# A change to a kernel

A Trainium2 kernel in Tile. Each change is traced through the code before it is run; then its result is given, and at the end why.

## The inputs

From the reference program:

~~~python
D_MODEL = 1024
BATCH = 1
SEQ = 512
DEPTH = 1
MEM_LEN = 256
POOL_WINDOWS = (2, 4, 8, 16)
POOL_GROUPS = 4
POOL_GROUP_DIM = D_MODEL // 8
POOL_DIM = POOL_GROUPS * POOL_GROUP_DIM
MLA_HEADS = 8
QK_NOPE_DIM = 128
QK_ROPE_DIM = 64
V_HEAD_DIM = 128
Q_LORA_RANK = 384
KV_LORA_RANK = 256
MLA_V_DIM = MLA_HEADS * V_HEAD_DIM
ROPE_THETA = 10000.0
Q_BLOCK = 128
XATTN_HEADS = 4
XATTN_HEAD_DIM = 128
XATTN_DIM = XATTN_HEADS * XATTN_HEAD_DIM
N_BRANCHES = 3
IN_SPLIT_SIZES = (POOL_DIM, Q_LORA_RANK, KV_LORA_RANK, QK_ROPE_DIM, XATTN_DIM, N_BRANCHES * D_MODEL)
D_IN = sum(IN_SPLIT_SIZES)
N_GROUPS = 4
EXPERTS_PER_GROUP = 8
N_EXPERTS = N_GROUPS * EXPERTS_PER_GROUP
TOP_K = 2
D_EXPERT = D_MODEL // 4
MOE_BLOCK = 128
RMS_EPS = 1e-6
NEG_INF = -1e30
kernel_name = "hybrid_pool_mla_memxattn_hmoe"
~~~

The reference program's inputs, by name, type and shape:

~~~text
x: float32 [1, 512, 1024]
mem: float32 [1, 256, 1024]
positions: int32 [1, 512]
mix_norm_g: float32 [1, 1024]
w_in: float32 [1, 1024, 4800]
gate_b: float32 [1, 3, 1024]
q_norm_g: float32 [1, 384]
w_uq: float32 [1, 384, 1536]
kv_norm_g: float32 [1, 256]
w_uk: float32 [1, 256, 1024]
w_uv: float32 [1, 256, 1024]
pool_w: float32 [1, 4, 128, 128]
pool_scale: float32 [1, 512]
mem_norm_g: float32 [1, 1024]
w_mem_kv: float32 [1, 1024, 1024]
w_br_pool: float32 [1, 512, 1024]
w_br_mla: float32 [1, 1024, 1024]
w_br_mem: float32 [1, 512, 1024]
w_out: float32 [1, 1024, 1024]
ffn_norm_g: float32 [1, 1024]
w_router_group: float32 [1, 1024, 4]
b_router_group: float32 [1, 4]
w_router_expert: float32 [1, 1024, 32]
b_router_expert: float32 [1, 32]
w_gate_e: float32 [1, 32, 1024, 256]
w_up_e: float32 [1, 32, 1024, 256]
w_down_e: float32 [1, 32, 256, 1024]
final_norm_g: float32 [1024]
~~~

## The kernel

This version passes the check below. Parts that the changes do not touch are left out, as marked.

~~~python
from contextlib import ExitStack
import numpy as np
import concourse.bass as bass
import concourse.tile as tile
from concourse import mybir
from concourse._compat import with_exitstack
F32 = mybir.dt.float32
F32R = mybir.dt.float32r
BF16 = mybir.dt.bfloat16
I32 = mybir.dt.int32
AF = mybir.ActivationFunctionType
OP = mybir.AluOpType
AX = mybir.AxisListType.X
PSUM = bass.MemoryType.PSUM
DRAM = bass.MemoryType.DRAM
T = 512
D = 1024
MEM = 256
KD = 8
HEADS = 8
XHEADS = 4
WINDOWS = (2, 4, 8, 16)
NG = 4
EPG = 8
NE = 32
DE = 256
CAP = 64
EPS = 1e-6
NEG = -1e30
C_IDENT, C_ONES, C_IOTA1, C_TOKS, C_IO4, C_IO32 = 0, 128, 256, 320, 448, 452
C_TOKID, C_TILE, C_INVF, C_SGN, C_CNT, C_END = 484, 488, 492, 493, 494, 558
B_IDENT, B_ONES, B_MASK, B_TRI = 0, 128, 256, 384
P_MIX, P_MEM, P_Q, P_KV, P_PS, P_GB, P_FFN, P_END = 0, 8, 16, 19, 21, 25, 49, 57
@with_exitstack
def trunk_and_moe(ctx, tc, a, out):
    nc = tc.nc
    v, s, g, pe = nc.vector, nc.scalar, nc.gpsimd, nc.tensor
    def pool(name, **kw):
        return tc.tile_pool(name=name, bufs=1, reuse_waits="tile", **kw)
    opened = []
    class Scope:
        def __init__(self, name, **kw):
            self.cm = pool(name, **kw)
            self.p = self.cm.__enter__()
            opened.append(self)
        def close(self):
            self.cm.__exit__(None, None, None)
            opened.remove(self)
    cst = Scope("cst").p
# ... lines 50 to 53 left out
    UA = UAs.p
    ACs = Scope("ac")
    AC = ACs.p
    UBs = Scope("ub")
    UB = UBs.p
# ... lines 59 to 62 left out
    PA = PAs.p
    n = [0]
    def nm(b):
        n[0] += 1
        return f"{b}{n[0]}"
    def at(dt=F32, shape=(128, 512)):
        return UA.tile(list(shape), dt, tag="u", name=nm("u"), bufs=8)
    def bt(dt=F32, shape=(128, 512)):
        return UB.tile(list(shape), dt, tag="u", name=nm("u"), bufs=5)
    def wt(tag, dt=F32R):
        return G2.tile([128, 1024], dt, tag=tag, name=nm(tag), bufs=3)
    def box():
        c = [W0.tile([128, 2, T], F32R, tag="e0", name=nm("box"), bufs=6) for _ in range(6)]
        return [x[:, i] for x in c for i in range(2)]
    def act(dt=F32):
        return AC.tile([128, 512], dt, tag="a", name=nm("a"), bufs=8)
    def gt(dt=F32, shape=(128, 512)):
        return G1.tile(list(shape), dt, tag="g", name=nm("g"), bufs=36)
    def mt(dt=F32, shape=(128, 512)):
        return G2.tile(list(shape), dt, tag="m", name=nm("m"), bufs=6)
    def rt(dt=F32, shape=(128, 1024)):
        return UA.tile(list(shape), dt, tag="r", name=nm("r"), bufs=3)
    def bank(p, tag, bufs, shape=(128, 512)):
        return p.tile(list(shape), F32, tag=tag, name=nm(tag), bufs=bufs)
    def mmb():
        return bank(PA, "mm", 4)
    K = cst.tile([128, C_END], F32, name="K")
    PR = cst.tile([128, P_END], F32, name="PR")
    KB = cst.tile([128, 512], BF16, name="KB")
    ident = K[:, C_IDENT:C_IDENT + 128]
    ones = K[:, C_ONES:C_ONES + 128]
    eps = cst.tile([128, 1], F32, name="eps")
    wr = cst.tile([128, KD, 36], F32, name="wr")
    brb = cst.tile([128, 36], F32, name="brb")
    sync = nc.sync
    def sub_lo(lo, x, hi, eng):
        eng.tensor_tensor(lo, x, hi.bitcast(F32), op=OP.subtract)
    def split(hi, lo, x, eng=None, scale=None):
        if scale is None:
            s.copy(hi, x)
            sub_lo(lo, x, hi, eng or v)
        else:
            s.activation(hi, x, AF.Copy, scale=scale)
            v.scalar_tensor_tensor(lo, x, scale, hi.bitcast(F32), op0=OP.mult, op1=OP.subtract)
    def rsqrt(dst, ms, inv):
        s.activation(dst, ms, AF.Sqrt, bias=eps[:, 0:1], scale=inv)
        v.reciprocal(dst, dst)
    GORDER = [(1, d) for d in range(KD)] + [(2, 0)] + [(0, d) for d in range(KD)] + [(2, d) for d in range(1, KD)]
# ... lines 111 to 126 left out
    LD = 3
    class Stream:
        raw, done, at = {}, {}, 0
        nload = nsplit = 0
        def cuts(self, c, cols):
            return (slice(0, 256), slice(256, cols)) if c == 0 else (slice(0, cols),)
        def load(self, upto):
            while self.nload < min(upto, len(chunks)):
                name, i, cols = chunks[self.nload]
                r = rt()
                for cs in self.cuts(self.nload, cols):
                    sync.dma_start(r[:, cs], a[name][i][:, cs])
                self.raw[self.nload] = r
                self.nload += 1
        def split(self, upto):
            while self.nsplit < min(upto, len(chunks)):
                c = self.nsplit
                self.load(c + 1)
                cols = chunks[c][2]
                r = self.raw.pop(c)
                hi, lo = wt("wh"), wt("wl")
                name = chunks[c][0]
                on_v = name == "w_o" or c < 2
                for cs in self.cuts(c, cols):
                    s.copy(hi[:, cs], r[:, cs])
                    sub_lo(lo[:, cs], r[:, cs], hi[:, cs], v if on_v else g)
                self.done[c] = (hi, lo)
                self.nsplit += 1
        def use(self, name, i, ahead=2):
            c = self.at
            assert chunks[c][:2] == (name, i), (chunks[c], name, i)
            self.at += 1
            self.split(c + 1 + ahead)
            self.load(self.nsplit + LD)
            return self.done.pop(c)
    WS = Stream()
    def mm3(ps, terms, start=True, stop=True):
        m = len(terms)
        for i, (lh, ll, rh, rl) in enumerate(terms):
            pe.matmul(ps, lhsT=lh, rhs=rh, start=start and i == 0, stop=False)
            pe.matmul(ps, lhsT=lh, rhs=rl, start=False, stop=False)
        for i, (lh, ll, rh, rl) in enumerate(terms):
            pe.matmul(ps, lhsT=ll, rhs=rh, start=False, stop=stop and i == m - 1)
    def kterms(w, rhs, n=KD, base=0):
        return [(w[0][:, (base + k) * 128:(base + k + 1) * 128], w[1][:, (base + k) * 128:(base + k + 1) * 128], rhs[k][0], rhs[k][1])
                for k in range(n)]
    late = []
    def defer(n, f):
        late.append([n, f])
    def tick():
        for e in late:
            e[0] -= 1
        for e in [e for e in late if e[0] <= 0]:
            late.remove(e)
            e[1]()
    order = tc.manual_schedule()
    order.__enter__()
    sync.dma_start(PR, a["params"])
    g.memset(eps, EPS)
    s.activation(brb[:, 0:1], eps, AF.Sqrt)
    wz = gt(BF16, (128, 512))
    v.memset(wz, 0.0)
    ps = mmb()
# ... lines 190 to 195 left out
    for k in range(KD):
        xrs.append(mt() if k < 6 else gt())
        sync.dma_start(xrs[k], a["xT"][:, k])
        if k == 0:
            WS.load(1)
        def square():
            sq, x = sqo.pop(0)
            s.activation(sq, x, AF.Square)
        xr = xrs[k]
        h, l = (xbox[2 * k], xbox[2 * k + 1]) if k < 6 else (bt(F32R), bt(F32R))
        gk = PR[:, P_MIX + k:P_MIX + k + 1]
        split(h, l, xr, scale=gk)
        if k == 0:
            WS.split(1)
        xs.append((h, l))
        sq = gt()
        if k % 2:
            sqo.append((sq, xr))
        else:
            g.tensor_tensor(sq, xr, xr, op=OP.mult)
        sqs.append(sq)
    WS.load(2)
    for sq in sqs[2::2]:
        g.tensor_tensor(sqs[0], sqs[0], sq, op=OP.add)
    WS.split(2)
    while sqo:
        square()
    sync.dma_start(K, a["consts"])
    acc = sqs[1]
    for sq in sqs[3::2] + sqs[:1]:
        v.tensor_tensor(acc, acc, sq, op=OP.add)
    rx = gt()
    def unit(name, i, rhs):
        w = WS.use(name, i)
        ps = mmb()
        mm3(ps, kterms(w, rhs))
        tick()
        return ps
    def inproj(c):
        return unit("w_in", c, xs)
    def scaled(ps, alloc, eng=None):
        z = alloc()
        v.tensor_tensor(z, ps, rx, op=OP.mult)
        return z
    def squared(z):
        q = gt()
        s.activation(q, z, AF.Square)
        return q
    def latent_norm(sq):
        ps = mmb()
        for i, q in enumerate(sq):
            pe.matmul(ps, lhsT=ones, rhs=q, start=i == 0, stop=i == len(sq) - 1)
        r = gt()
        rsqrt(r, ps, 1.0 / (128 * len(sq)))
        return r
    def latent_end(z, r, gcol, res):
        v.scalar_tensor_tensor(z, z, PR[:, gcol:gcol + 1], r, op0=OP.mult, op1=OP.mult)
        h, l = gt(F32R), gt(F32R)
        split(h, l, z, g)
        res.append((h, l))
    ms = []
    macc = [None]
    yd = dram.tile([2 * T, D], F32, name="yd")
    def clear_yd():
        z = gt()
        g.memset(z, 0.0)
        for i in range(2 * T // 128):
            for j in range(2):
                sync.dma_start(yd[i * 128:(i + 1) * 128, j * 512:(j + 1) * 512], z)
    def mem_prep(k2):
        mr = mrs[k2]
        h, l = at(F32R, (128, 2, MEM)), at(F32R, (128, 2, MEM))
        for j in range(2):
            split(h[:, j], l[:, j], mr[:, j], scale=PR[:, P_MEM + 2 * k2 + j:P_MEM + 2 * k2 + j + 1])
            ms.append((h[:, j], l[:, j]))
        sq = gt()
        s.activation(sq, mr.rearrange("p a b -> p (a b)"), AF.Square)
        if macc[0] is None:
            macc[0] = sq
        else:
            v.tensor_tensor(macc[0], macc[0], sq, op=OP.add)
    mrs = []
    for k2 in range(4):
        mrs.append(gt(F32, (128, 2, MEM)))
    p0 = inproj(0)
    for k2 in range(4):
        sync.dma_start(mrs[k2], a["memT"][:, 2 * k2:2 * k2 + 2])
    pwr = gt()
    sync.dma_start(pwr, a["pool_w"])
    p1 = inproj(1)
    ps = mmb()
    pe.matmul(ps, lhsT=ones, rhs=acc, start=True, stop=True)
    rsqrt(rx, ps, 1.0 / D)
    sync.dma_start(wr, a["w_r"])
    v.tensor_tensor(wr, wr, PR[:, P_FFN:P_FFN + KD].unsqueeze(2).broadcast_to([128, KD, 36]), op=OP.mult)
    sync.dma_start(brb, a["b_r"].broadcast_to([128, 36]))
    kb, pos, ang = gt(), gt(I32), gt()
    sync.dma_start(kb, a["consts_b"])
    sync.dma_start(pos, a["positions"].broadcast_to([128, T]))
    s.copy(KB, kb)
    v.tensor_copy(ang, pos)
    v.tensor_scalar(ang, ang, K[:, C_INVF:C_INVF + 1], None, op0=OP.mult)
    ckv, cq = [], []
    p2 = inproj(2)
    zk = [scaled(p0, gt), scaled(p1, gt)]
    sk = [squared(z) for z in zk]
    p3 = inproj(3)
    mem_prep(0)
    zq = [scaled(p2, gt)]
    sq_ = [squared(zq[0])]
    p4 = inproj(4)
    mem_prep(1)
    zq.append(scaled(p3, gt))
    sq_.append(squared(zq[1]))
    rk = latent_norm(sk)
    p5 = inproj(5)
    zq.append(scaled(p4, gt))
    sq_.append(squared(zq[2]))
    for i in range(2):
        latent_end(zk[i], rk, P_KV + i, ckv)
    clear_yd()
    yp = [None] * 4
    pw = gt(F32R), gt(F32R)
    split(*pw, pwr, g)
    kr = None
    rm = gt()
    rmp = cst.tile([128, 2], F32, name="rmp")
    for gi, w in enumerate(WINDOWS):
        pu = inproj(6 + gi)
        if gi == 0:
            kr = scaled(p5, gt)
            rq = latent_norm(sq_)
            mem_prep(2)
        if gi == 1:
            mem_prep(3)
            v.tensor_tensor(macc[0][:, :MEM], macc[0][:, :MEM], macc[0][:, MEM:], op=OP.add)
        u = scaled(pu, mt)
        if gi == 3:
            st = mmb()
# ... lines 335 to 351 left out
        v.scalar_tensor_tensor(cur, cur, 1.0 / w, u, op0=OP.mult, op1=OP.subtract)
        h, l = gt(F32R), gt(F32R)
        defer(2, lambda h=h, l=l, cur=cur: split(h, l, cur, g))
        def mix(gi=gi, h=h, l=l):
            ps = mmb()
            sl = slice(gi * 128, (gi + 1) * 128)
            mm3(ps, [(pw[0][:, sl], pw[1][:, sl], h, l)])
            yh, yl = gt(F32R), gt(F32R)
            split(yh, yl, ps, scale=PR[:, P_PS + gi:P_PS + gi + 1])
            yp[gi] = (yh, yl)
        defer(5, mix)
# ... lines 363 to 365 left out
    def softmax(S, w):
        st4 = cst.tile([128, 4], F32, tag="st4", name=nm("st4"), bufs=6)
        v.reduce_max(st4[:, 0:1], S[:, :w], axis=AX, negate=True)
        P = mt()
        s.activation(P[:, :w], S[:, :w], AF.Exp, bias=st4[:, 0:1], accum_out=st4[:, 1:2])
        def finish():
            v.reciprocal(st4[:, 2:3], st4[:, 1:2])
            v.tensor_scalar(P[:, :w], P[:, :w], st4[:, 2:3], None, op0=OP.mult)
        return P, finish
    def ptile():
        return UB.tile([128, 1664], F32R, tag="pt", name=nm("pt"), bufs=2)
    gates = [[None] * KD for _ in range(3)]
    gext = []
    def gate_alloc(b, d):
        if b == 1:
            return act()
        if b == 0:
            return at()
        if d == 0:
            return bt()
        if d <= 5:
            return gt()
        if not gext:
            gext.append(ptile())
        return gext[0][:, (d - 6) * 512:(d - 5) * 512].bitcast(F32)
    sig = []
    def gate_units():
        for b, d in GORDER:
            w = WS.use("w_in", 14 + b * 8 + d)
            ps = mmb()
            tm = kterms(w, xs)
            for k, (lh, ll, rh, rl) in enumerate(tm):
                pe.matmul(ps, lhsT=lh, rhs=rh, start=k == 0, stop=False)
                pe.matmul(ps, lhsT=lh, rhs=rl, start=False, stop=False)
                if k == 5:
                    yield
            for k, (lh, ll, rh, rl) in enumerate(tm):
                pe.matmul(ps, lhsT=ll, rhs=rh, start=False, stop=k == KD - 1)
            t = gate_alloc(b, d)
            v.tensor_tensor(t, ps, rx, op=OP.mult)
            gates[b][d] = t
            c = P_GB + b * 8 + d
            f = (lambda t=t, c=c: s.activation(t, t, AF.Sigmoid, bias=PR[:, c:c + 1]))
            if sig is not None and mem_busy[0]:
                sig.append(f)
            else:
                f()
            yield
    mem_busy = [False]
    GU = gate_units()
    def fill():
        next(GU, None)
        tick()
    km = []
    for h_ in range(XHEADS):
# ... lines 421 to 427 left out
        v.tensor_tensor(t[:, :MEM], ps[:, :MEM], rm[:, :MEM], op=OP.mult)
        kk = gt(F32R)
        split(kk[:, :MEM], kk[:, MEM:], t[:, :MEM])
        km.append(kk)
    vps = [mmb(), mmb()]
    for c in range(4):
# ... lines 434 to 436 left out
        for j in range(2):
            js = slice(j * 128, (j + 1) * 128)
            mm3(vps[j], [(ms[2 * c + i][0][:, js], ms[2 * c + i][1][:, js], w[0][:, i * 512:(i + 1) * 512], w[1][:, i * 512:(i + 1) * 512])
                         for i in range(2)], start=c == 0, stop=c == 3)
    vm = []
    for j in range(2):
        h, l = gt(F32R), gt(F32R)
        split(h, l, vps[j], scale=rmp[:, j:j + 1])
        vm.append((h, l))
    mem_busy[0] = True
    xq = []
    for h_ in range(XHEADS):
        z = scaled(inproj(10 + h_), mt)
        h, l = at(F32R), at(F32R)
        split(h, l, z, scale=128.0 ** -0.5)
        xq.append((h, l))
    ym = []
    for h_ in range(XHEADS):
# ... lines 455 to 457 left out
        for i in range(4):
            S = bank(PA, "s", 2)
            qs = slice(i * 128, (i + 1) * 128)
            mm3(S[:, :MEM], [(qh[:, qs], ql[:, qs], km[h_][:, :MEM], km[h_][:, MEM:])])
            P, fin = softmax(S, MEM)
            Ps.append(P)
# ... lines 464 to 466 left out
        for i in range(4):
            qs = slice(i * 128, (i + 1) * 128)
            tp = bank(PA, "tp", 2, (128, 4, 128))
            for j in range(2):
                pe.transpose(tp[:, j], Ps[i][:, j * 128:(j + 1) * 128], ident)
            dh = ph[:, :1024].rearrange("p (j q) -> p j q", j=2)[:, :, qs]
            dl = pl[:, :1024].rearrange("p (j q) -> p j q", j=2)[:, :, qs]
            split(dh, dl, tp[:, 0:2])
            if i % 2:
                fill()
# ... lines 477 to 484 left out
    TWO_PI = 2.0 * np.pi
    c1 = 6.28125
    c2 = 2029.0 / 2 ** 20
    c3 = float(TWO_PI - c1 - c2)
    MAGIC = 12582912.0
    PI_LO = 3.1415925
    def table(quarter):
        t, m = gt(), mt()
        v.tensor_scalar(m, ang, 1.0 / TWO_PI, 0.25 * quarter, op0=OP.mult, op1=OP.add)
        v.tensor_scalar(m, m, MAGIC, -MAGIC, op0=OP.add, op1=OP.add)
        v.scalar_tensor_tensor(t, m, -c1, ang, op0=OP.mult, op1=OP.add)
        v.scalar_tensor_tensor(t, m, -c2, t, op0=OP.mult, op1=OP.add)
        v.scalar_tensor_tensor(t, m, -c3, t, op0=OP.mult, op1=OP.add)
        v.tensor_scalar(t, t, float(np.pi / 2) * quarter, PI_LO, op0=OP.add, op1=OP.min)
        v.tensor_scalar(t, t, -PI_LO, None, op0=OP.max)
        return t
    def swap(src):
        b = mt()
        for q in range(4):
            o = (q ^ 1) * 32
            s.copy(b[q * 32:(q + 1) * 32], src[o:o + 32])
        return b
# ... lines 507 to 517 left out
    K2, kl = gt(F32R), gt(F32R)
# ... lines 519 to 528 left out
    def proj_r(p):
# ... lines 530 to 537 left out
        def rest():
            A, B = Q2[p]
            s.activation(A[0:64], x[0:64], AF.Copy, scale=scale)
            s.activation(B[64:128], x[64:128], AF.Copy, scale=scale)
            v.scalar_tensor_tensor(A[64:128], x[0:64], scale, A[0:64].bitcast(F32), op0=OP.mult, op1=OP.subtract)
            v.scalar_tensor_tensor(B[0:64], x[64:128], scale, B[64:128].bitcast(F32), op0=OP.mult, op1=OP.subtract)
        defer(3, rest)
    part = gates[0]
    for d in range(KD):
        w = WS.use("w_bpm", d)
        res = []
        for j, y in enumerate((yp, ym)):
            ps = mmb()
            mm3(ps, kterms(w, y, 4, 4 * j))
# ... lines 552 to 560 left out
    W = {}
    def sizes(e):
        if e % 6 < 5:
            return tuple((c, 2) for c in range(0, 12, 2))
        return tuple((c, 2) for c in range(0, 6, 2)) + tuple((c, 1) for c in range(6, 12))
    def piece(e, c, n_):
        if e % 6 < 4:
            p, q, b = (W0, "e0", 6) if e % 6 == 0 else (W1, "e1", 18)
            return p.tile([128, 2, T], F32, tag=q, name=nm("e"), bufs=b)
        if n_ == 1:
            return mt().unsqueeze(1)
        t = wt("wl", F32) if e % 6 == 5 else wt("wh", F32) if 2 <= c < 8 else rt()
        return t.rearrange("p (a b) -> p a b", b=T)
    def load_expert(e, lo=0, hi=12):
        if e >= NE:
            return
        if lo == 0:
            W[e] = [None] * 12
        for c, n_ in sizes(e):
            if lo <= c < hi:
                t = piece(e, c, n_)
                sync.dma_start(t, a["w_e"][e, :, c * T:(c + n_) * T].rearrange("p (k f) -> p k f", f=T))
                W[e][c:c + n_] = [t[:, j] for j in range(n_)]
    def proj_v(p, half, w):
        if half == 0:
            V[p] = []
        ps = mmb().rearrange("p (a b) -> p a b", a=2)
        for i in range(2):
            ts_ = slice((2 * half + i) * 128, (2 * half + i + 1) * 128)
            mm3(ps[:, i], [(ckv[k][0][:, ts_], ckv[k][1][:, ts_], w[0][:, k * 256:(k + 1) * 256], w[1][:, k * 256:(k + 1) * 256])
                           for k in range(2)])
        if p % 2:
            h, l = bt(F32R), bt(F32R)
        else:
            h, l = hbox[8 + 2 * half], hbox[9 + 2 * half]
        h, l = (e.rearrange("p (a b) -> p a b", a=2) for e in (h, l))
        split(h, l, ps)
        V[p] += [(h[:, 0], l[:, 0]), (h[:, 1], l[:, 1])]
    def proj_q(h_, part):
        if part == 0:
            QK[h_] = [WS.use("w_qk", h_, 1 if h_ % 2 else 2), mmb()]
        w, ps = QK[h_][:2]
        mm3(ps, kterms(w, cq, 3)[part:part + 1], start=part == 0, stop=part == 2)
        if part == 2:
            qh, ql = hbox[4 * (h_ % 2)], hbox[4 * (h_ % 2) + 1]
            split(qh, ql, ps, scale=scale)
            QK[h_] = [qh, ql, w]
    def proj_k(h_):
        w = QK[h_].pop()
        ps = mmb()
        mm3(ps, kterms(w, ckv, 2, 3))
        kh, kl_ = hbox[4 * (h_ % 2) + 2], hbox[4 * (h_ % 2) + 3]
        split(kh, kl_, ps)
        QK[h_] += [kh, kl_]
    def scores(h_, i):
        qh, ql, kh, kl_ = QK[h_]
        A = Q2[h_ // 2][h_ % 2]
        rb = slice((h_ % 2) * 64, (h_ % 2) * 64 + 64)
        w = (i + 1) * 128
        qs = slice(i * 128, w)
        S = bank(PA, "s", 2)
        mm3(S[:, :w], [(qh[:, qs], ql[:, qs], kh[:, :w], kl_[:, :w])], stop=False)
        pe.matmul(S[:, :w], lhsT=A[:, qs], rhs=K2[:, :w], start=False, stop=False)
        pe.matmul(S[:, :w], lhsT=A[rb, qs], rhs=kl[rb, :w], start=False, stop=False)
        pe.matmul(S[:, i * 128:w], lhsT=KB[:, 0:128], rhs=KB[:, B_MASK:B_MASK + 128], start=False, stop=True)
        P, fin = softmax(S, w)
        PT[h_, i] = P
        defer(1, fin)
    def trans(h_, i):
        P = PT.pop((h_, i))
        if i == 3:
            PT[h_] = (ptile(), ptile())
        ph, pl = PT[h_]
        tp = bank(PA, "tp", 2, (128, 4, 128))
        for j in range(i + 1):
            pe.transpose(tp[:, j], P[:, j * 128:(j + 1) * 128], ident)
        split(score_blocks(ph, i), score_blocks(pl, i), tp[:, :i + 1])
    def mix_v(h_):
        ph, pl = PT.pop(h_)
        vv = V[h_ // 2]
        ps = mmb()
        hs = slice((h_ % 2) * 128, (h_ % 2) * 128 + 128)
        for n_, (vi, p) in enumerate(((0, ph), (1, ph), (0, pl))):
            for j in range(4):
                pe.matmul(ps[:, j * 128:], lhsT=vv[j][vi][:, hs], rhs=p[:, 512 * j:512 * j + T - j * 128],
                          start=n_ == 0 and j == 0, stop=n_ == 2 and j == 3)
        h, l = gt(F32R), gt(F32R)
        split(h, l, ps)
        yb[h_] = (h, l)
    hbox = box()
# ... lines 651 to 658 left out
    bl = {}
    def lat(d, ks, stop=False):
        if d not in bl:
            bl[d] = (WS.use("w_bl", d, 0 if d < 3 else 2), mmb())
        w, ps = bl[d]
        tm = [(w[0][:, k * 128:(k + 1) * 128], w[1][:, k * 128:(k + 1) * 128], yb[k][0], yb[k][1]) for k in ks]
        mm3(ps, tm, start=ks[0] == 0, stop=stop)
    SEQ = "S3 Q0 Q1 S2 t0 Q2 K S1 T3 PV T2 V S0 T1".split()
    L7 = {"Q0": [(0, [0])], "Q1": [(0, [1])], "Q2": [(0, [2])], "K": [(0, [3, 4])], "V": [(0, [5]), (1, [0, 1])]}
    for h_ in range(HEADS):
        for op in SEQ:
            k, i = op[0], op[1:]
            if k == "S":
                scores(h_, int(i))
            elif k == "t":
                if h_:
                    trans(h_ - 1, int(i))
                continue
            elif k == "T":
                trans(h_, int(i))
                continue
            elif k == "P":
                if h_:
                    mix_v(h_ - 1)
            elif h_ == HEADS - 1:
                for d, ks in L7[op]:
                    lat(d, ks)
            elif k == "Q":
                proj_q(h_ + 1, int(i))
                if i != "2":
                    continue
            elif k == "K":
                proj_k(h_ + 1)
            elif k == "V" and h_ % 2:
                p = (h_ + 1) // 2
                wv[p] = WS.use("w_v", p)
                proj_v(p, 0, wv[p])
            elif k == "V":
                proj_v(h_ // 2, 1, wv.pop(h_ // 2))
            tick()
            if (h_, op) in ((6, "V"), (7, "K")):
                WS.split(WS.nsplit + 1)
                WS.load(WS.nsplit + LD)
    lat(0, [6])
    rest = [int(x[1]) for x in SEQ if x[0] == "t"]
    lat(1, [2, 3])
    for x in rest[:-1]:
# ... lines 706 to 715 left out
    def merge(d):
        ps = bl[d][1]
        t = mt()
        v.tensor_tensor(t, ps, gates[1][d], op=OP.mult)
        v.tensor_tensor(t, t, part[d], op=OP.add)
        gates[1][d] = part[d] = None
        h, l = act(F32R), at(F32R)
        split(h, l, t, v if d == KD - 1 else g)
        merged.append((h, l))
# ... lines 725 to 733 left out
    W1 = Scope("w1", side="right").p
    xd = dram.tile([T, D], F32, name="xd")
# ... lines 736 to 751 left out
    def logits(d, xr):
        for t in range(4):
            pe.matmul(lgs[:, t, 0:36], lhsT=xr[:, t * 128:(t + 1) * 128], rhs=wr[:, d], start=d == 0, stop=d == KD - 1)
    def warm(n):
        ps = bank(PB, "mm", 2)
        for i in range(n):
            pe.matmul(ps, lhsT=KB[:, 0:128], rhs=KB, start=True, stop=True)
    def row_sums(sq):
        st = bank(PB, "mm", 2, (128, 4))
        for t in range(4):
            pe.matmul(st[:, t:t + 1], lhsT=sq[:, t * 128:(t + 1) * 128], rhs=ones[:, 0:1], start=True, stop=True)
        return st
    def turn_x(d, xr):
        tp = bank(PB, "tr", 2, (128, 4, 128))
        for t in range(4):
            pe.transpose(tp[:, t], xr[:, t * 128:(t + 1) * 128], ident)
        return tp
    def keep_x(d, tp):
        s.copy(ACC[:, :, d], tp)
        if d in (3, 6, 7):
            e = {3: 0, 6: 4, 7: 7}[d]
            for t in range(4):
                s.dma_start(xd[t * 128:(t + 1) * 128, e * 128:(d + 1) * 128], ACC[:, t, e:d + 1].rearrange("p a b -> p (a b)"))
    bl.clear()
    ACC = W1.tile([128, 4, KD, 128], F32, name="ACC")
    PAs.close()
    PBs = Scope("pb", space=PSUM)
    PB = PBs.p
# ... lines 780 to 782 left out
    XB = W1.tile([128, 3, T], F32, name="XB")
    def load_x(d):
        if d < KD:
            xrs.append(XB[:, d % 3])
            sync.dma_start(xrs[d], a["xT"][:, d])
    load_x(0)
    for d in range(KD):
# ... lines 790 to 800 left out
        if d == KD - 2:
            msq = cst.tile([128, 4], F32, name="msq")
# ... lines 803 to 806 left out
        else:
            g.tensor_tensor(sq, xr, xr, op=OP.mult)
            if ssum is None:
                ssum = sq
            else:
                g.tensor_tensor(ssum, ssum, sq, op=OP.add)
        if d in (1, 3, 5):
# ... lines 814 to 823 left out
    r2 = cst.tile([128, 4], F32, name="r2")
# ... lines 825 to 827 left out
    ACs.close()
    C2 = Scope("c2").p
    def ct2(dt=F32):
        return C2.tile([128, 1024], dt, tag="y", name=nm("y"), bufs=3)
    XG = [ct2(), XB[:, 0:2].rearrange("p a b -> p (a b)")]
# ... lines 833 to 835 left out
    L = R1[:, :, 0:36]
    v.tensor_tensor(L, lgs[:, :, 0:36], r2.unsqueeze(2).broadcast_to([128, 4, 36]), op=OP.mult)
    v.tensor_tensor(L, L, brb.unsqueeze(1).broadcast_to([128, 4, 36]), op=OP.add)
    sm = sm[:, 0:64].rearrange("p (a b) -> p a b", b=4)
    def bc(x, *shape):
        while len(x.shape) < len(shape):
            x = x.unsqueeze(len(x.shape))
        return x.broadcast_to(list(shape))
    def row(c, w):
        return K[:, c:c + w].unsqueeze(1).broadcast_to([128, 4, w])
    def first_max(dst, x, tmp, mx, ix, c, w, op=OP.is_equal):
        v.tensor_reduce(mx, x, axis=AX, op=OP.max)
        v.tensor_tensor(tmp, x, bc(mx, 128, 4, w), op=OP.is_equal)
        v.scalar_tensor_tensor(tmp, tmp, -100.0, row(c, w), op0=OP.mult, op1=OP.add)
        v.tensor_reduce(ix, tmp, axis=AX, op=OP.min)
        v.tensor_tensor(dst, tmp, bc(ix, 128, 4, w), op=op)
    Lg = L[:, :, 0:4]
    og = R2[:, 0, 8:24].rearrange("p (t a) -> p t a", a=4)
    tg = R2[:, :, 4:8]
    first_max(og, Lg, tg, sm[:, 0], sm[:, 1], C_IO4, 4, OP.not_equal)
    Le = R2[:, :, 32:64]
    v.scalar_tensor_tensor(Le.rearrange("p t (a b) -> p t a b", a=4), og.unsqueeze(3).broadcast_to([128, 4, 4, 8]), NEG,
                           L[:, :, 4:36].rearrange("p t (a b) -> p t a b", a=4), op0=OP.mult, op1=OP.add)
    A1 = R2[:, :, 64:96]
# ... lines 860 to 864 left out
    Ab = cst.tile([128, 4, NE], BF16, name="Ab")
    v.tensor_tensor(Ab, A1, A2, op=OP.add)
    cps = bank(PB, "mm", 2, (128, 4, 32))
    for t in range(4):
        for j in range(t):
            pe.matmul(cps[:, t], lhsT=KB[:, B_ONES:B_ONES + 128], rhs=Ab[:, j], start=j == 0, stop=False)
        pe.matmul(cps[:, t], lhsT=KB[:, B_TRI:B_TRI + 128], rhs=Ab[:, t], start=t == 0, stop=True)
    code = cst.tile([128, 4, NE], F32, name="code")
    v.scalar_tensor_tensor(code, cps, 1.0, Ab, op0=OP.add, op1=OP.mult)
    PBs.close()
    PC = Scope("pc", space=PSUM).p
    iota = K[:, C_IOTA1:C_IOTA1 + CAP].unsqueeze(1).unsqueeze(1)
    toks = K[:, C_TOKS:C_TOKS + 128].unsqueeze(1).broadcast_to([128, 4, 128])
    HALF = (slice(0, CAP), slice(CAP, 2 * CAP))
    def ut(shape, dt=F32):
        return at(dt, shape)
    class Pair:
        def __init__(self, p, cd, inf, wts=None, scattered=False):
            self.cd, self.inf, self.wts, self.xe, self.scattered = cd, inf, wts, [], scattered
            self.XG = XG[p % 2]
        def onehot(self):
            self.P = C2.tile([128, 4, 128], F32R, tag="P", name=nm("P"), bufs=2)
            v.tensor_tensor(self.P.rearrange("p t (a b) -> p t a b", b=CAP), iota.broadcast_to([128, 4, 2, CAP]),
                            self.cd.unsqueeze(3).broadcast_to([128, 4, 2, CAP]), op=OP.is_equal)
        def by_slot(self, x, w):
            ips = bank(PC, "at", 1, (128, w))
            for t in range(4):
                pe.matmul(ips, lhsT=self.P[:, t], rhs=x[:, t], start=t == 0, stop=t == 3)
            return ips
        def fetch(self, tok):
            ix = cst.tile([128, 1], I32, tag="ix", name=nm("ix"), bufs=2)
            v.tensor_scalar(ix, tok, float(T), None, op0=OP.add)
            g.indirect_dma_start(out=self.XG, out_offset=None, in_=xd[:, :], in_offset=bass.IndirectOffsetOnAxis(ap=ix[:, :1], axis=0),
                                 bounds_check=T - 1, oob_is_err=False)
        def turn_x(self, c):
            ps = bank(PC, "xe", 2, (128, 4, 128))
            for j in range(4):
                k = 4 * c + j
                pe.transpose(ps[:, j], self.XG[:, k * 128:(k + 1) * 128], ident)
            x = ut((128, 4, 128))
            for j in range(4):
                k = P_FFN + 4 * c + j
                s.activation(x[:, j], ps[:, j], AF.Copy, scale=PR[:, k:k + 1])
            self.xe.append(x)
        def info(self):
            ips = self.by_slot(self.inf, 10)
            it = cst.tile([128, 12], F32, tag="it", name=nm("it"), bufs=5)
            v.tensor_copy(it[:, 0:10], ips)
            v.tensor_tensor(it[:, 10:11], it[:, 4:5], it[:, 5:6], op=OP.add)
            for b, r in enumerate(HALF):
                v.tensor_tensor(it[r, 11:12], it[r, b:b + 1], it[r, b + 2:b + 3], op=OP.add)
            self.it, self.rs, self.wt = it, it[:, 10:11], it[:, 11:12]
            if self.scattered:
                self.to = cst.tile([128, 1], I32, tag="to", name=nm("to"), bufs=5)
                for b, r in enumerate(HALF):
                    v.tensor_scalar(self.to[r], it[r, 8 + b:9 + b], float(2 * T), None, op0=OP.add)
        def where(self):
            tk = cst.tile([128, 4], F32, tag="tk", name=nm("tk"), bufs=2)
            v.tensor_scalar(tk, K[:, C_TILE:C_TILE + 4], self.it[:, 6:7], -1.0, op0=OP.subtract, op1=OP.mult)
            self.PT = ut((128, 4, 128), F32R)
            v.tensor_tensor(self.PT, toks, tk.unsqueeze(2).broadcast_to([128, 4, 128]), op=OP.is_equal)
        def up(self, k):
            if k == 0:
                self.gu = bank(PC, "gu", 2)
            gu = self.gu
            for b, r in enumerate(HALF):
                pe.matmul(gu[r], lhsT=self.xe[k // 4][:, k % 4, r], rhs=self.wts[b][k], start=k == 0, stop=k == KD - 1)
            if k == KD - 1:
                self.a = ut((128, 512))
                s.activation(self.a[:, 0:256], gu[:, 0:256], AF.Silu, scale=self.rs)
                v.scalar_tensor_tensor(self.a[:, 0:256], gu[:, 256:512], self.rs, self.a[:, 0:256], op0=OP.mult, op1=OP.mult)
        def turn(self):
            tp = bank(PC, "at", 1, (128, 2, 128))
            for j in range(2):
                pe.transpose(tp[:, j], self.a[:, j * 128:(j + 1) * 128], ident)
            self.aT = self.a[:, 256:512].rearrange("p (a b) -> p a b", a=2)
            s.copy(self.aT, tp)
        def down(self, Y=None, mid=None):
            ys = []
            if self.scattered:
                y = ct2()
                for hf in range(2):
                    hs = slice(hf * 512, (hf + 1) * 512)
                    ps = self.down_half(hf)
                    if hf:
                        v.tensor_scalar(y[:, hs], ps, self.wt, None, op0=OP.mult)
                    else:
                        s.activation(y[:, hs], ps, AF.Copy, scale=self.wt)
                g.indirect_dma_start(out=yd[:, :], out_offset=bass.IndirectOffsetOnAxis(ap=self.to[:, :1], axis=0), in_=y, in_offset=None,
                                     bounds_check=2 * T - 1, oob_is_err=False)
                return
            for hf in range(2):
                ys.append(self.down_half(hf))
            wt = self.wt
            self.y = (ct2(F32R), ct2(F32R)) if Y is None else Y
            for hf in range(2):
                hs = slice(hf * 512, (hf + 1) * 512)
                s.activation(self.y[0][:, hs], ys[hf], AF.Copy, scale=wt)
                if hf and mid:
                    mid()
                v.scalar_tensor_tensor(self.y[1][:, hs], ys[hf], wt, self.y[0][:, hs].bitcast(F32), op0=OP.mult, op1=OP.subtract)
        def down_half(self, hf):
            y = bank(PC, "y", 2)
            for k in range(2):
                for b, r in enumerate(HALF):
                    pe.matmul(y[r], lhsT=self.aT[:, k, r], rhs=self.wts[b][8 + 2 * k + hf], start=k == 0, stop=k == 1)
            return y
    def combine(i, *qs):
        t, hs = i // 2, slice((i % 2) * 512, (i % 2) * 512 + 512)
        cb = bank(PC, "cb", 1) if i % 2 else bank(PC, "xe", 2)
        for n_, q in enumerate(qs):
            for j in range(2):
                pe.matmul(cb, lhsT=q.PT[:, t], rhs=q.y[j][:, hs], start=n_ == 0 and j == 0, stop=n_ == len(qs) - 1 and j == 1)
        dst = ACC[:, t].rearrange("p a b -> p (a b)")[:, hs]
        v.tensor_tensor(dst, dst, cb, op=OP.add)
    NP = NE // 2
    tokr = cst.tile([128, 4, 2], F32R, name="tokr")
    v.tensor_copy(tokr, bc(K[:, C_TOKID:C_TOKID + 4], 128, 4, 2))
    SC = NP - 3
    PP = [Pair(p, code[:, :, 2 * p:2 * p + 2], None, scattered=p < SC) for p in range(NP)]
    PP[0].onehot()
    PP[0].fetch(PP[0].by_slot(tokr, 2)[:, 0:1])
    PP[1].onehot()
    ips = PP[1].by_slot(tokr, 2)
    ps = bank(PC, "y", 2)
    for i in range(8):
        pe.matmul(ps, lhsT=KB[:, 0:128], rhs=KB, start=True, stop=True)
    PP[0].turn_x(0)
    PP[0].turn_x(1)
    PP[1].fetch(ips[:, 0:1])
    t4 = R1[:, :, 36:40]
    v.tensor_tensor(t4, Lg, bc(sm[:, 0], 128, 4, 4), op=OP.subtract)
    s.activation(t4, t4, AF.Exp)
    v.tensor_reduce(sm[:, 6], t4, axis=AX, op=OP.add)
    v.tensor_tensor(sm[:, 7], sm[:, 4], sm[:, 2], op=OP.subtract)
    s.activation(sm[:, 8], sm[:, 7], AF.Exp)
    s.activation(sm[:, 12], sm[:, 8], AF.Silu)
    v.scalar_tensor_tensor(sm[:, 9], sm[:, 8], 1.0, sm[:, 6], op0=OP.add, op1=OP.mult)
    v.reciprocal(sm[:, 10], sm[:, 9])
    v.tensor_tensor(sm[:, 11], sm[:, 10], sm[:, 8], op=OP.mult)
    Wd = R1[:, :, 96:128]
    v.tensor_tensor(t32, A1, bc(sm[:, 10], 128, 4, 32), op=OP.mult)
    v.tensor_tensor(Wd, A2, bc(sm[:, 11], 128, 4, 32), op=OP.mult)
    v.tensor_tensor(Wd, Wd, t32, op=OP.add)
    tok = K[:, C_TOKID:C_TOKID + 4]
    INF = W1.tile([128, 4, NE // 2, 10], F32R, name="INF")
    def pairs(x):
        return x.rearrange("p t (a b) -> p t a b", b=2)
    v.tensor_copy(INF[:, :, :, 0:2], pairs(Wd))
# ... lines 1014 to 1023 left out
    nt = cst.tile([128, NE // 2 + 2], F32, name="nt")
    flag = cst.tile([128, 1], I32, name="flag")
    v.reduce_max(nt[:, 0:16], mps.rearrange("p (a b) -> p a b", b=2), axis=AX)
    v.reduce_max(nt[:, 16:17], nt[:, 0:16], axis=AX)
    v.tensor_scalar(flag, nt[:, 16:17], float(CAP), None, op0=OP.is_gt)
    for p in range(NP):
        PP[p].inf = INF[:, :, p]
    def overflow():
        cdd = dram.tile([NP, 128, 4, 2], F32, name="cdd")
        ind = dram.tile([NP, 128, 4, 10], F32, name="ind")
        ntd = dram.tile([128, NP], F32, name="ntd")
        for t in range(4):
            sync.dma_start(cdd[:, :, t].rearrange("a p b -> p a b"), pairs(code)[:, t])
            sync.dma_start(ind[:, :, t].rearrange("a p b -> p a b"), INF[:, t].bitcast(F32))
        sync.dma_start(ntd, nt[:, 0:16])
        with tc.For_i(0, NP, 1) as p:
            ct = cst.tile([128, 2], F32, name="ct")
            sync.dma_start(ct[:, 0:1], ntd[:, bass.ds(p, 1)])
            more = cst.tile([128, 1], I32, name="more")
            v.tensor_scalar(more, ct[:, 0:1], float(CAP), None, op0=OP.is_gt)
            with tc.If(nc.values_load(more[0:1, 0:1], min_val=0, max_val=1) > 0):
                cd = cst.tile([128, 4, 2], F32, name="cd")
                fr = cst.tile([128, 4, 10], F32, name="fr")
                inf = cst.tile([128, 4, 10], F32R, name="inf")
                sync.dma_start(cd, cdd[bass.ds(p, 1)].rearrange("a p t b -> p (a t) b"))
                sync.dma_start(fr, ind[bass.ds(p, 1)].rearrange("a p t b -> p (a t) b"))
                v.tensor_copy(inf, fr)
                wts = []
                for b in range(2):
                    src = a["w_e"].rearrange("(q two) p f -> q two p f", two=2)[bass.ds(p, 1), b].rearrange("a p f -> p (a f)")
                    wts.append([])
                    for c, n_ in sizes(1):
                        t = piece(1, c, n_)
                        sync.dma_start(t, src[:, c * T:(c + n_) * T].rearrange("p (k f) -> p k f", f=T))
                        wts[b] += [t[:, j] for j in range(n_)]
                left = cst.tile([128, 8], F32, name="left")
                v.tensor_scalar(left[:, 0:7], K[:, C_IOTA1:C_IOTA1 + 7], float(CAP), ct[:, 0:1], op0=OP.mult, op1=OP.is_lt)
                v.reduce_sum(left[:, 7:8], left[:, 0:7], axis=AX)
                last = cst.tile([128, 1], I32, name="last")
                v.tensor_scalar(last, left[:, 7:8], 1.0, None, op0=OP.add)
                with tc.For_i(1, nc.values_load(last[0:1, 0:1], min_val=2, max_val=8), 1):
                    v.tensor_scalar(cd, cd, -float(CAP), None, op0=OP.add)
                    q = Pair(1, cd, inf, wts)
                    q.onehot()
                    q.info()
                    q.fetch(q.it[:, 6:7])
                    q.where()
                    q.turn_x(0)
                    q.turn_x(1)
                    for k in range(KD):
                        q.up(k)
                    q.turn()
                    q.down((wt("wh"), wt("wl")))
                    for i in range(8):
                        combine(i, q)
    def load(p, lo, hi):
        for e in (2 * p, 2 * p + 1):
            load_expert(e, lo, hi)
    SEQ0 = "U0 U1 U2 U3 U4 U5 U6 o2 j0 U7 j1 x0 i2 o3 x1".split()
    SEQM = "o U0 c U1 j c U2 t w U3 c x0 U4 c D U5 c x1 U6 c f U7 c".split()
    todo = []
    rb = []
    for p, q in enumerate(PP):
        q.wts = [W.pop(2 * p), W.pop(2 * p + 1)]
        if p == NP - 2:
            gf = XG[0]
            sync.dma_start(gf, a["final_g"].broadcast_to([128, D]))
        last = p == NP - 1
        for op in (SEQ0 if p == 0 else SEQM):
            if op[0] == "U":
                k = int(op[1])
                q.up(k)
                if k % 2:
                    load(p + 3, k - 1, k + 1)
            elif op == "c" and todo:
                todo.pop(0)()
            elif op[0] == "x" and not last:
                PP[p + 1].turn_x(int(op[1]))
            elif op == "w" and p >= SC:
                q.where()
            elif op[0] in "ojif" and p + 3 < NP:
                for n_ in [int(op[1])] if p == 0 else [p + 3] if p > 1 or op == "o" else [3, 4]:
                    if op[0] == "o":
                        PP[n_].onehot()
                    if op[0] in "ij":
                        PP[n_].info()
                    if op[0] in "if":
                        PP[n_].fetch(PP[n_].it[:, 6:7])
            elif op == "t":
                PP[p - 1].turn()
            elif op == "D":
                PP[p - 1].down()
                load(p + 2, 8, 12)
                if p > SC:
                    todo += [lambda i=i, q=PP[p - 1]: combine(i, q) for i in range(8)]
                if p == NP - 2:
                    for t in range(4):
                        for r_ in range(2):
                            rb.append(W1.tile([128, 2, T], F32, tag="e1", name=nm("rb"), bufs=18))
                            sync.dma_start(rb[-1], yd[r_ * T + t * 128:r_ * T + (t + 1) * 128].rearrange("p (a b) -> p a b", b=T))
                if last:
                    for i, y in enumerate(rb):
                        x = ACC[:, i // 2].rearrange("p a b -> p (a b)")
                        v.tensor_tensor(x, x, y.rearrange("p a b -> p (a b)"), op=OP.add)
    while todo:
        todo.pop(0)()
    q.turn()
    order.__exit__(None, None, None)
    with tc.If(nc.values_load(flag[0:1, 0:1], min_val=0, max_val=1) > 0):
        overflow()
    order = tc.manual_schedule()
    order.__enter__()
    junk = rt()
    fs = cst.tile([128, 4, 4], F32, name="fs")
    def close(t, hf):
        combine(2 * t + hf, q)
        x = ACC[:, t].rearrange("p a b -> p (a b)")
        hs = slice(hf * 512, hf * 512 + 512)
        s.activation(junk[:, hs], x[:, hs], AF.Square, accum_out=fs[:, t, hf:hf + 1])
        if hf == 0:
            g.tensor_scalar(fs[:, t, 2:3], fs[:, t, 0:1], 1.0 / D, EPS, op0=OP.mult, op1=OP.add)
            g.tensor_tensor(x[:, hs], x[:, hs], gf[:, hs], op=OP.mult)
            return
        s.activation(fs[:, t, 3:4], fs[:, t, 1:2], AF.Sqrt, bias=fs[:, t, 2:3], scale=1.0 / D)
    def scale(t):
        x = ACC[:, t].rearrange("p a b -> p (a b)")
        r = fs[:, t, 3:4]
        v.reciprocal(r, r)
        s.activation(x[:, :512], x[:, :512], AF.Copy, scale=r)
        v.scalar_tensor_tensor(x[:, 512:], x[:, 512:], r, gf[:, 512:], op0=OP.mult, op1=OP.mult)
        (sync if t % 2 else s).dma_start(out[0, t * 128:(t + 1) * 128], x)
    def mid():
        s.activation(fs[:, 0, 0:1], q.y[0][:, 1023:1024].bitcast(F32), AF.Sqrt, bias=eps[:, 0:1], scale=0.0)
        close(0, 0)
# ... lines 1158 to 1168 left out
def score_blocks(t, i):
    b = t[:, 128 * i:128 * i + 128]
    return bass.AP(tensor=b.tensor, offset=b.offset, ap=[list(b.ap[0]), [384, i + 1], [1, 128]])
def layout(i):
# ... lines 1173 to 1187 left out
    c[:, C_INVF] = np.tile(invf, 4)
    c[:, C_SGN] = np.tile(np.repeat(np.array([-1.0, 1.0]), 32), 2)
    for gi, w in enumerate(WINDOWS):
        c[:, C_CNT + 16 * gi:C_CNT + 16 * (gi + 1)] = np.float32(w) / np.minimum(np.arange(16) + 1, w).astype(np.float32)
    def cols(x, m):
        return x.reshape(m, 128).T
    p = np.concatenate([cols(i["mix_norm_g"], 8), cols(i["mem_norm_g"], 8), cols(i["q_norm_g"], 3), cols(i["kv_norm_g"], 2),
                        cols(i["pool_scale"], 4), cols(i["gate_b"], 24), cols(i["ffn_norm_g"], 8)], axis=1)
    def ktile(w):
        return w.reshape(-1, 128, w.shape[1]).transpose(1, 0, 2)
    def mtiles(w, m):
        k = w.shape[0] // 128
        return f(w.reshape(k, 128, m, 128).transpose(2, 1, 0, 3).reshape(m, 128, k * 128))
# ... lines 1201 to 1233 left out
def kernel(**inputs):
    import concourse.bacc as bacc
    from concourse.bass_utils import run_bass_kernel_spmd
    arrays = layout({k: np.asarray(x) for k, x in inputs.items()})
    nc = bacc.Bacc("TRN2", target_bir_lowering=False, num_devices=1)
    aps = {k: nc.dram_tensor(f"in_{k}", x.shape, mybir.dt.from_np(x.dtype), kind="ExternalInput").ap() for k, x in arrays.items()}
    out = nc.dram_tensor("out_0_dram", (1, T, D), F32, kind="ExternalOutput").ap()
    with tile.TileContext(nc) as tc:
        trunk_and_moe(tc, aps, out)
    r = run_bass_kernel_spmd(nc, [{f"in_{k}": x for k, x in arrays.items()}], core_ids=[0])
    return r.results[0]["out_0_dram"]
~~~

## The check

Each version is built for the chip and then run in the instruction-level simulator with its race detector on. The run must end, and the outputs must be finite and agree with the reference within bounds. A version can fail by a data race, a semaphore race, a deadlock, NaN or inf, wrong values, a read of memory that it has not written, or a refusal by the build. The simulator fills memory that was never written with NaN and refuses most reads of bytes that still belong to an earlier tile. Tile gives a tile its slot at its first write; tiles of one tag take their slots in the order in which the code first writes them, while other ready work may be reordered; a deadlock over slots is found when the kernel is built.

## Change 1, to the kernel above

~~~diff
--- before.py
+++ after.py
@@ -256,12 +256,6 @@
     ms = []
     macc = [None]
     yd = dram.tile([2 * T, D], F32, name="yd")
-    def clear_yd():
-        z = gt()
-        g.memset(z, 0.0)
-        for i in range(2 * T // 128):
-            for j in range(2):
-                sync.dma_start(yd[i * 128:(i + 1) * 128, j * 512:(j + 1) * 512], z)
     def mem_prep(k2):
         mr = mrs[k2]
         h, l = at(F32R, (128, 2, MEM)), at(F32R, (128, 2, MEM))
@@ -313,7 +307,6 @@
     sq_.append(squared(zq[2]))
     for i in range(2):
         latent_end(zk[i], rk, P_KV + i, ckv)
-    clear_yd()
     yp = [None] * 4
     pw = gt(F32R), gt(F32R)
     split(*pw, pwr, g)
@@ -390,8 +383,14 @@
         return gext[0][:, (d - 6) * 512:(d - 5) * 512].bitcast(F32)
     sig = []
     def gate_units():
-        for b, d in GORDER:
+        z = cst.tile([128, 64], F32, name="z")
+        g.memset(z, 0.0)
+        for n_, (b, d) in enumerate(GORDER):
             w = WS.use("w_in", 14 + b * 8 + d)
+            if n_ >= 8:
+                n_ -= 8
+                dst = yd[n_ // 2 * 128:(n_ // 2 + 1) * 128, n_ % 2 * 512:(n_ % 2 + 1) * 512].rearrange("p (a b) -> p a b", b=64)
+                sync.dma_start(dst, z.unsqueeze(1).broadcast_to([128, 8, 64]))
             ps = mmb()
             tm = kterms(w, xs)
             for k, (lh, ll, rh, rl) in enumerate(tm):
@@ -615,13 +614,12 @@
     def scores(h_, i):
         qh, ql, kh, kl_ = QK[h_]
         A = Q2[h_ // 2][h_ % 2]
-        rb = slice((h_ % 2) * 64, (h_ % 2) * 64 + 64)
         w = (i + 1) * 128
         qs = slice(i * 128, w)
         S = bank(PA, "s", 2)
         mm3(S[:, :w], [(qh[:, qs], ql[:, qs], kh[:, :w], kl_[:, :w])], stop=False)
         pe.matmul(S[:, :w], lhsT=A[:, qs], rhs=K2[:, :w], start=False, stop=False)
-        pe.matmul(S[:, :w], lhsT=A[rb, qs], rhs=kl[rb, :w], start=False, stop=False)
+        pe.matmul(S[:, :w], lhsT=A[:, qs], rhs=kl[:, :w], start=False, stop=False)
         pe.matmul(S[:, i * 128:w], lhsT=KB[:, 0:128], rhs=KB[:, B_MASK:B_MASK + 128], start=False, stop=True)
         P, fin = softmax(S, w)
         PT[h_, i] = P
@@ -883,7 +881,7 @@
             self.cd, self.inf, self.wts, self.xe, self.scattered = cd, inf, wts, [], scattered
             self.XG = XG[p % 2]
         def onehot(self):
-            self.P = C2.tile([128, 4, 128], F32R, tag="P", name=nm("P"), bufs=2)
+            self.P = ut((128, 4, 128), F32R) if self is PP[2] else C2.tile([128, 4, 128], F32R, tag="P", name=nm("P"), bufs=2)
             v.tensor_tensor(self.P.rearrange("p t (a b) -> p t a b", b=CAP), iota.broadcast_to([128, 4, 2, CAP]),
                             self.cd.unsqueeze(3).broadcast_to([128, 4, 2, CAP]), op=OP.is_equal)
         def by_slot(self, x, w):
@@ -980,7 +978,7 @@
     NP = NE // 2
     tokr = cst.tile([128, 4, 2], F32R, name="tokr")
     v.tensor_copy(tokr, bc(K[:, C_TOKID:C_TOKID + 4], 128, 4, 2))
-    SC = NP - 3
+    SC = NP // 2
     PP = [Pair(p, code[:, :, 2 * p:2 * p + 2], None, scattered=p < SC) for p in range(NP)]
     PP[0].onehot()
     PP[0].fetch(PP[0].by_slot(tokr, 2)[:, 0:1])
@@ -992,6 +990,8 @@
     PP[0].turn_x(0)
     PP[0].turn_x(1)
     PP[1].fetch(ips[:, 0:1])
+    PP[2].onehot()
+    PP[2].fetch(PP[2].by_slot(tokr, 2)[:, 0:1])
     t4 = R1[:, :, 36:40]
     v.tensor_tensor(t4, Lg, bc(sm[:, 0], 128, 4, 4), op=OP.subtract)
     s.activation(t4, t4, AF.Exp)
@@ -1079,10 +1079,14 @@
     def load(p, lo, hi):
         for e in (2 * p, 2 * p + 1):
             load_expert(e, lo, hi)
-    SEQ0 = "U0 U1 U2 U3 U4 U5 U6 o2 j0 U7 j1 x0 i2 o3 x1".split()
-    SEQM = "o U0 c U1 j c U2 t w U3 c x0 U4 c D U5 c x1 U6 c f U7 c".split()
+    SEQ0 = "U0 U1 U2 U3 U4 U5 U6 j0 U7 j1 j2 x0 o x1 j f".split()
+    SEQM = "o U0 c a U1 j c U2 t w U3 c a x0 U4 c D U5 c a x1 U6 c f U7 c a".split()
     todo = []
     rb = []
+    def read_back(i):
+        y = W1.tile([128, 2, T], F32, tag="e1", name=nm("rb"), bufs=18)
+        sync.dma_start(y, yd[i % 2 * T + i // 2 * 128:i % 2 * T + i // 2 * 128 + 128].rearrange("p (a b) -> p a b", b=T))
+        rb.append((ACC[:, i // 2].rearrange("p a b -> p (a b)"), y.rearrange("p a b -> p (a b)")))
     for p, q in enumerate(PP):
         q.wts = [W.pop(2 * p), W.pop(2 * p + 1)]
         if p == NP - 2:
@@ -1095,20 +1099,25 @@
                 q.up(k)
                 if k % 2:
                     load(p + 3, k - 1, k + 1)
+                    if p == NP - 3:
+                        read_back(k // 2)
             elif op == "c" and todo:
                 todo.pop(0)()
+            elif op == "a" and p > NP - 3 and rb:
+                x, y = rb.pop(0)
+                v.tensor_tensor(x, x, y, op=OP.add)
             elif op[0] == "x" and not last:
                 PP[p + 1].turn_x(int(op[1]))
             elif op == "w" and p >= SC:
                 q.where()
-            elif op[0] in "ojif" and p + 3 < NP:
-                for n_ in [int(op[1])] if p == 0 else [p + 3] if p > 1 or op == "o" else [3, 4]:
-                    if op[0] == "o":
-                        PP[n_].onehot()
-                    if op[0] in "ij":
-                        PP[n_].info()
-                    if op[0] in "if":
-                        PP[n_].fetch(PP[n_].it[:, 6:7])
+            elif op[0] in "ojf" and p + 3 < NP:
+                n_ = int(op[1]) if len(op) > 1 else p + 3
+                if op[0] == "o":
+                    PP[n_].onehot()
+                if op[0] == "j":
+                    PP[n_].info()
+                if op[0] == "f":
+                    PP[n_].fetch(PP[n_].it[:, 6:7])
             elif op == "t":
                 PP[p - 1].turn()
             elif op == "D":
@@ -1117,14 +1126,8 @@
                 if p > SC:
                     todo += [lambda i=i, q=PP[p - 1]: combine(i, q) for i in range(8)]
                 if p == NP - 2:
-                    for t in range(4):
-                        for r_ in range(2):
-                            rb.append(W1.tile([128, 2, T], F32, tag="e1", name=nm("rb"), bufs=18))
-                            sync.dma_start(rb[-1], yd[r_ * T + t * 128:r_ * T + (t + 1) * 128].rearrange("p (a b) -> p a b", b=T))
-                if last:
-                    for i, y in enumerate(rb):
-                        x = ACC[:, i // 2].rearrange("p a b -> p (a b)")
-                        v.tensor_tensor(x, x, y.rearrange("p a b -> p (a b)"), op=OP.add)
+                    for i in range(4, 8):
+                        read_back(i)
     while todo:
         todo.pop(0)()
     q.turn()
~~~

### Trace

1. Hunks in order.
 - `clear_yd` and its call go.
 - `gate_units` gains `z` (cst, 256 bytes per partition) and 16 DMAs into `yd`.
 - `scores` multiplies all 128 rows of A by all of `kl`.
 - `onehot` puts the P of PP[2] in UA tag "u" (8 slots).
 - `SC` goes from 13 to 8.
 - PP[2] is built and fetched before the router weights.
 - SEQ0 and SEQM are reworded, with new op `a`.
 - `read_back` (tag "e1") replaces the block of eight reads; its adds are spread over `a`.
 - The o/j/f branch loses `i`.

2. Is all of `yd` cleared? GORDER has 8+1+8+7 = 24 entries. `if n_ >= 8` gives n_-8 = 0..15. Trip 0 writes rows 0:128, columns 0:512. Trip 7 writes rows 384:512, columns 512:1024. Trip 15 writes rows 896:1024, columns 512:1024. That is eight row blocks by two halves, so all 1024 rows. The source step 0 is allowed, since a source may repeat. `g.memset(z, 0.0)` precedes them. The later scatter into `yd` is ordered by Tile as a write after a write. This closes provided the generator is run out, which gates[0..2] need anyway.

3. Scores. An even A holds hi in rows 0:64 and lo in 64:128; an odd one is the reverse. The old line used `kl[rb, :w]` with rb at both halves, so both halves of `kl` are read in the old text too. The lines that write `kl` are left out. The new product is hi·kl + lo·kl, a smaller residue than before. Shapes are [128,128] by [128,w], legal.

4. PP[2] early. `self is PP[2]` is evaluated only after `PP = [...]`. `XG[p % 2]` is XG[0], whose reads by `PP[0].turn_x(0)` and `turn_x(1)` come earlier. Bank "at" has one slot; `ips` of PP[1] is last read in `PP[1].fetch(ips[:, 0:1])`, before the by_slot of PP[2]. Tag "u": xe0, xe0', P2, a0, xe1, xe1' are six live at most, and P2 ends at `j2`. Tag "P": P0, P1, then P3 after j0. The fetch of PP[3] into XG[1] comes at `f`, after `x1` has read it. Fine.

5. Tag "it", 5 slots: pair 0 issues info 0, 1, 2, 3. Pair 1 issues info 4 at `j`, then down(0) at D. Pair 2 issues info 5 after down(0). Five live, which fits.

6. read_back. At p = 13, k = 1, 3, 5, 7 gives i = 0..3; at p = 14, D gives 4..7. SEQM has four `a`: p = 14 takes four, p = 15 takes four. The last scatter is down(7), at p = 8, before all reads. Slots of "e1": experts 25, 26, 27 hold 18. Four pieces of 31 take slots of 25; rb 0 and 1 take the last two of 25, freed by down(12), whose own operands are loaded already. The remaining reads take slots of 26, freed by the U steps. No cycle here.

7. Now SC = 8. Pairs 8 to 15 use `self.y = (ct2(F32R), ct2(F32R))`. Tag "y" has bufs=3, and `XG = [ct2(), ...]` holds one slot to the end (fetches, then `gf`). Two slots remain, so hi and lo of pair n need the slots of hi and lo of pair n-1, which are free only after combine 7 of pair n-1 has read them.

8. How many combines run per pair? Each D with p > SC adds 8. SEQM has `c` after U0, j, U3, U4, then D, then after U5, U6, U7: four before and three after, so seven. One extra is left over each round. With SC = 13 it could pile up only once: p = 14 adds 8, seven run, one is left at the D of p = 15. With SC = 8:
 - p=9: add 8, 3 run, 5 left.
 - p=10: 4 run, 1 left at D; add 8, 3 run (7 of pair 8; 0, 1 of pair 9), 6 left.
 - p=11: 4 run, leaving 6, 7 of pair 9 at D; add 8, run 6, 7, then 0 of pair 10; 7 left.
 - p=12: 1, 2, 3, 4 of pair 10 run; 5, 6, 7 of pair 10 are left at D.

9. Can the backlog of one or two be met? At D, down issues `s.activation(self.y[0]...)` on ScalarE and `v.scalar_tensor_tensor(self.y[1]...)` on VectorE; both stop for the slots. TensorE goes on: its down_half matmuls and U5 need neither. Combine 6 writes bank "xe" (2 slots) and combine 7 bank "cb" (1 slot), and the former users of both were added by VectorE ahead of the blocked instruction. So p=10 and p=11 proceed, with TensorE releasing y later in the text.

10. The backlog of three, p = 12. After D come combine 5 (cb), turn_x(1) (xe), combine 6 (xe), combine 7 (cb), by `cb = bank(PC, "cb", 1) if i % 2 else bank(PC, "xe", 2)`.
 - Combine 7 cannot write cb until `v.tensor_tensor(dst, dst, cb, ...)` of combine 5 has read it.
 - That add stands on VectorE behind the `v.scalar_tensor_tensor` of down(11).
 - That instruction reads y[0], written by the ScalarE activation of down(11), and itself writes a y slot.
 - The activation's slot is held by the y of pair 10 until combine 7 has read it.
 This closes a ring: combine 7, add 5, down(11) on VectorE, down(11) on ScalarE, combine 7. The Trainium skill (PSUM page, engine vs sequencer instructions) states that the ScalarE and VectorE queues are strict FIFO, so the add cannot pass at run time once queued behind it.

11. Could a scheduler hoist add 5? The region is inside `order = tc.manual_schedule()`, whose purpose is the written order. If instructions were nevertheless reordered when ready, add 5 could go first and the ring would open. That remains the one doubt. Another slot does not appear: XG[0] is still read by turn_x of pair 14 and as `gf`.

12. Even if p = 12 were passed, the backlog at D grows to 4 at p = 13, 5 at p = 14 and 6 at p = 15, each needing more adds than cb's single bank allows.

13. Weighing. The clear, the wider rope product, the early PP[2] and the read-back all trace clean. The certain concern is the y slots: seven combines per pair against eight added, two free slots, one cb bank. The ring first appears at D of p = 12 and should show while slots are given out at build. Forecast: a deadlock, barring reordering under the manual schedule.

Verdict before the run: it deadlocks (chance of passing: 17 in 100).

### Result

The version deadlocked.

~~~text
DeadlockException: Deadlock detected!
Tile y1290_6138 (needed by I-6140, InstActivation from kernel.py::960) is waiting for a slot of tag 'y' of pool 'c2' (bufs=3); all of that tag's slots are held by y1253_6003, y1254_6004, y896_4581.
Tile cb1308_6196 (needed by I-6197, InstMatmult from kernel.py::975) is waiting for a slot of tag 'cb' of pool 'pc' (bufs=1); all of that tag's slots are held by cb1300_6162.
Tile rb1311_6209 (needed by I-6210, InstDMACopy from kernel.py::1088) is waiting for a slot of tag 'e1' of pool 'w1' (bufs=18); all of that tag's slots are held by e1201_5806, e1202_5808, e1209_5836, e1210_5838, e1221_5880, e1222_5882, e1223_5886, e1224_5888, e1231_5920, e1232_5922, e1255_6009, e1256_6011, e1257_6013, e1258_6015, e1275_6076, e1283_6106, e1299_6160, e1307_6194.
If the tiles on a line above must be live at the same time, raise bufs= for their tag or give some of them another tag.
  line 1244, in kernel: with tile.TileContext(nc) as tc:
~~~

## Trying a fix

Step 10 found it: y1290 is down(11) at p = 12; y1253 and y1254 are pair 10's hi and lo, y896 XG[0]; cb1308 is combine 7, cb1300 combine 5. rb1311 only follows, awaiting down(12). Supply the eighth `c` per pair, before D.

~~~diff
--- before.py
+++ after.py
@@ -1081,5 +1081,5 @@
             load_expert(e, lo, hi)
     SEQ0 = "U0 U1 U2 U3 U4 U5 U6 j0 U7 j1 j2 x0 o x1 j f".split()
-    SEQM = "o U0 c a U1 j c U2 t w U3 c a x0 U4 c D U5 c a x1 U6 c f U7 c a".split()
+    SEQM = "o U0 c a U1 j c U2 c t w U3 c a x0 U4 c D U5 c a x1 U6 c f U7 c a".split()
     todo = []
     rb = []
~~~

Three combines run after each D and five before the next, so the backlog at D is 0 and both y slots are released by earlier text. Tag "u" peaks at seven of eight tiles: three PT, three xe, one a. The e1 reads get their slots once down(12) runs. The added combine uses xe or cb, whose adds stand ahead on VectorE. Left: wrong values from the unprinted `kl` rows, or space for `z`. Chance of passing: 86 in 100.

The patched version passed the check.

The pass confirms that eight `c` per pair cure the fault; nothing of change 1 is undone, though one more combine per pair now precedes `t` and `w`. The patched version was not run on a chip, and the `kl` product was not tested alone. "awaiting down(12)" and "once down(12) runs" are false: U1 of p = 13, earlier in the text, already frees two e1 slots, enough for the first reads. The count of seven tiles of tag "u" is one too high for the printed lines: the third PT has its last read at the `c` before D, and the third xe is first written at `x1`, after D, so at most six are live at once.

## Why change 1 failed

The waits for slots that the message prints decide, together with the written order under `tc.manual_schedule()`: a tile waits until the last use of a slot's holder, and a use written later cannot help if it stands behind the wait. Before the change, `SC = NP - 3` kept the backlog to one combine, at the D of p = 15, so seven `c` sufficed.

On a chip. The build stops while the instructions are being ordered, so no program exists and nothing reaches a chip.

The trace in hindsight. The forecast was right, and by the real cause. Steps 7 to 10 decided it, and the names in the message confirm the round that step 10 gives.

Step 6 is false in "The remaining reads take slots of 26, freed by the U steps": the U steps of p = 13 free four slots of expert 26 and four of expert 27, and two pieces of expert 31 need slots as well. Its "rb 0 and 1 take the last two of 25, freed by down(12)" is also false: `read_back(0)` and `read_back(1)` are written before D, and U1 of p = 13 already frees two slots, the first piece of 26 and of 27. Its finding of no cycle stands.

The result settles the doubt of step 11: the add was not hoisted. Step 3 rested partly on the unseen writers of `kl`; the patched version keeps that product and passes.

To carry over. When a change makes more rounds queue deferred work that holds slots, count what is queued against what is drained per round, carry the backlog to the last round, and check whether the drains left after the next allocation need a bank whose release stands behind that allocation.
